# A change to a kernel

A Trainium2 kernel in Tile. Each change is traced through the code before it is run; then its result is given, and at the end why.

## The inputs

From the reference program:

~~~python
D_MODEL = 1024
BATCH = 1
SEQ = 1024
DEPTH = 2
CHUNK = 64
Q_BLOCK = 128
FOX_HEADS = 8
FOX_HEAD_DIM = 64
FOX_WIDTH = FOX_HEADS * FOX_HEAD_DIM
POOL_WINDOWS = (2, 4, 8, 16)
POOL_GROUPS = len(POOL_WINDOWS)
POOL_WIDTH = D_MODEL - FOX_WIDTH
POOL_GROUP_DIM = POOL_WIDTH // POOL_GROUPS
EVEN_IN_WIDTH = 3 * FOX_WIDTH + FOX_HEADS + POOL_WIDTH
LRU_WIDTH = D_MODEL
LRU_HEADS = 4
LRU_HEAD_DIM = LRU_WIDTH // LRU_HEADS
CONV_WIDTH = 4
LRU_C = 8.0
D_FF = -(-8 * D_MODEL // (3 * 256)) * 256
RMS_EPS = 1e-6
DEPTH_2 = 1
MLSTM_HEADS = 4
MLSTM_WIDTH = D_MODEL
MLSTM_HEAD_DIM = MLSTM_WIDTH // MLSTM_HEADS
MLSTM_CHUNK = 128
S5_WIDTH = D_MODEL // 2
S5_GROUP = 16
S5_GROUPS = S5_WIDTH // S5_GROUP
S5_STATE = 64
DT_MIN = 0.001
DT_MAX = 0.1
N_BRANCHES = 2
NORM_EPS = 1e-6
IN_TOTAL = 3 * MLSTM_WIDTH + 2 * MLSTM_HEADS + 2 * S5_WIDTH + N_BRANCHES * D_MODEL
_first_inputs = second_inputs
_narrow_inputs = second_inputs
_drawn_inputs = setup_inputs
def setup_inputs(seed=0):
    out = dict(first_inputs(seed))
    for name, value in second_inputs(seed + 1).items():
        if name != "x":
            out[name + "_2"] = value
    return out
def setup_inputs(seed=0):
    import zlib
    import numpy as np
    out = dict(_drawn_inputs(seed))
    spreads = {}
    factors = {'od_b_a': 22.238, 'od_b_x': 8.0, 'b_i_2': 3.681, 'b_glu_2': 2.885}
    for name, (base, spread) in spreads.items():
        noise = np.random.default_rng([zlib.crc32(name.encode()), seed]).standard_normal(out[name].shape)
        drawn = base * np.exp(spread * noise) if base else spread * noise
        out[name] = __import__('jax').numpy.asarray(drawn.astype(out[name].dtype))
    for name, factor in factors.items():
        out[name] = (out[name] * factor).astype(out[name].dtype)
    return out
~~~

## The kernel

This version passes the check below. Parts that the changes do not touch are left out, as marked.

~~~python
from contextlib import ExitStack
from itertools import chain
import numpy as np
import concourse.bass as bass
import concourse.tile as tile
from concourse import mybir
from concourse._compat import with_exitstack
from concourse.masks import make_identity
F32 = mybir.dt.float32
F32R = mybir.dt.float32r
I32 = mybir.dt.int32
BF16 = mybir.dt.bfloat16
AF = mybir.ActivationFunctionType
ALU = mybir.AluOpType
AX = mybir.AxisListType
PSUM = bass.MemoryType.PSUM
D = 1024
NT = 8
T = 512
NH = 2
FFT = 22
EPS = 1e-6
NEG = -1e30
GATE, UP, DOWN = 0, 22, 0
PI = 3.141592653589793
MAGIC = 12582912.0
def f(ap):
    return ap.bitcast(F32)
class Pair:
    def __init__(self, hi, lo):
        self.t = hi, lo
    def __getitem__(self, key):
        assert key[0] == slice(None)
        t = self.t[key[1]]
        return t[(slice(None),) + key[2:]] if len(key) > 2 else t
class Weights:
    def __init__(self, parts, q=4, k0=0):
        self.parts, self.q, self.k0 = parts, q, k0
    def h(self, k):
        k += self.k0
        return self.parts[k // self.q][:, 0, k % self.q]
    def l(self, k):
        k += self.k0
        return self.parts[k // self.q][:, 1, k % self.q]
    def part(self, k0):
        return Weights(self.parts, self.q, self.k0 + k0)
class Model:
    def __init__(self, ctx, tc, io, slots=27, nt2=18):
        self.tc, self.nc, self.io = tc, tc.nc, io
        nc = self.nc
        P = lambda name, bufs=1, **k: ctx.enter_context(tc.tile_pool(name=name, bufs=bufs, **k))
# ... lines 52 to 57 left out
        self.ident = c.tile([128, 128], F32, name="ident")
        make_identity(nc, self.ident)
        self.ones2 = c.tile([128, 2], F32, name="ones2")
        nc.vector.memset(self.ones2, 1.0)
        self.pv = c.tile([128, io["pv"].shape[1]], F32, name="pvt")
# ... lines 63 to 67 left out
    held, turns = (), 0
    def store(self, dst, t):
        self.held = list(self.held) + [(self.turns + 12, dst, t)]
    def flush(self, upto=1 << 30):
        while self.held and self.held[0][0] <= upto:
            _, dst, t = self.held.pop(0)
            self.nc.sync.dma_start(dst, t)
    def tick(self, n=1):
        self.turns += 1
        self.flush(self.turns)
        for e in list(self.bg):
            e[2] += n * e[1]
            while e[2] >= 1:
                e[2] -= 1
                if next(e[0], self) is self:
                    self.bg.remove(e)
                    break
    spread = 1
    def etick(self, n=1):
        if not self.spread:
            self.tick(n)
    def drain(self, g=None):
        if g is None:
            while self.bg:
                self.tick()
            return
        for _ in g:
            pass
        self.bg = [e for e in self.bg if e[0] is not g]
    def start(self, g, rate=1):
        self.bg = list(self.bg) + [[g, rate, 0]]
        return g
    def setup(self):
        pass
    def col(self, name, k, n=1):
        o = self.io["pvmap"][name] + k
        return self.pv[:, o:o + n]
    def _t(self, shape, dt, tag, bufs, name):
        return self.p.tile(list(shape), dt, tag=tag, bufs=bufs, name=name)
    def t4(self, name, shape=(128, 2, T), dt=F32R):
        return self._t(shape, dt, "t4", self.nslots, name)
    def t2(self, name, shape=(128, T), dt=F32):
        return self._t(shape, dt, "t2", self.nt2, name)
    def pair(self, name):
        return Pair(self.t2(name, dt=F32R), self.t2(name, dt=F32R))
    def small(self, name, shape, dt=F32, bufs=2):
        return self._t(shape, dt, name, bufs, name)
    def ps(self, name, shape=(128, T), dt=F32):
        return self.pp.tile(list(shape), dt, tag="ps", bufs=3, name=name)
    def pa(self, name, shape=(128, T), dt=F32):
        return self.pp.tile(list(shape), dt, tag="pa", bufs=3, name=name)
    def pn(self, name, shape=(128, T), dt=F32):
        return self.pp.tile(list(shape), dt, tag="pn", bufs=2, name=name)
    ahead = 90
    def early(self, n):
        return self.tc.high_priority(offset=n)
    def wraw(self, src):
        nk = src.shape[1]
        with self.early(self.ahead):
            raw = self.p.tile([128, 8, 128], F32, tag="raw", bufs=3, name="raw")[:, :nk]
            self.nc.sync.dma_start(raw, src)
        return raw
    def wsplit(self, raw, first=False):
        nc = self.nc
        nk = raw.shape[1]
        with self.early(self.ahead):
            sp = self.p.tile([128, 2, 4, 128], F32R, tag="wsp", bufs=8, name="wsp")[:, :, :nk]
            if first:
                nc.gpsimd.tensor_scalar(sp[:, 0], raw, 1.0, 0.0, ALU.mult, ALU.add)
            else:
                nc.scalar.activation(sp[:, 0], raw, AF.Copy)
        with self.early(self.ahead):
            nc.vector.tensor_tensor(sp[:, 1], raw, f(sp[:, 0]), ALU.subtract)
        return sp
    def wtile(self, src, first=False):
        raw = self.wraw(src)
        return Weights([self.wsplit(raw[:, k:min(k + 4, src.shape[1])], first) for k in range(0, src.shape[1], 4)])
    def wquad(self, s0, s1, rest=False):
        G = self.nc.gpsimd
# ... lines 147 to 150 left out
        def split(n, raw):
            w[n] = Weights([self.wsplit(raw)], q)
        if not rest:
            split("a11", r0[:, lo])
        with self.early(self.ahead):
            t = self.p.tile([128, 8, 128], F32, tag="wss", bufs=1, name="wss")
            G.tensor_tensor(t[:, lo], r1[:, lo], r1[:, hi], ALU.add)
        with self.early(self.ahead):
            G.tensor_tensor(t[:, hi], t[:, lo], r0[:, lo], ALU.subtract)
        with self.early(self.ahead):
            t4 = self.p.tile([128, 4, 128], F32, tag="ws1", bufs=1, name="ws1")[:, :q]
            G.tensor_tensor(t4, r0[:, hi], t[:, hi], ALU.subtract)
        with self.early(self.ahead):
            G.tensor_tensor(r1[:, lo], r0[:, lo], r1[:, lo], ALU.subtract)
        split("s1", t[:, lo])
# ... lines 166 to 172 left out
    def wpair(self, arr, c, ks=slice(None)):
        return [self.wtile(arr[2 * c + i][:, ks]) for i in range(2)]
    def mm3(self, ps, sp, xs, wk0=0, order=None, part=(0, None), bg=0):
        nc = self.nc
        order = order or range(len(xs))
        for i, k in list(enumerate(order))[slice(*part)]:
            h, l = sp.h(wk0 + k), sp.l(wk0 + k)
            nc.tensor.matmul(ps, h, xs[k][:, 0], start=i == 0, stop=False)
            nc.tensor.matmul(ps, h, xs[k][:, 1], start=False, stop=False)
            nc.tensor.matmul(ps, l, xs[k][:, 0], start=False, stop=i == len(xs) - 1)
            if bg and self.spread:
                self.tick(bg / len(xs))
    def split(self, src, name, scale=1.0, dst=None, low=None):
        nc = self.nc
        t = dst if dst is not None else self.t4(name)
        nc.scalar.activation(t[:, 0], src, AF.Copy, scale=scale)
        if isinstance(scale, float) and scale == 1.0:
            (low or nc.vector).tensor_tensor(t[:, 1], src, f(t[:, 0]), ALU.subtract)
        else:
            nc.vector.scalar_tensor_tensor(t[:, 1], src, scale, f(t[:, 0]), ALU.mult, ALU.subtract)
        return t
    def fetch(self, srcs, ahead=3):
        srcs, q = list(srcs), []
        self.flush()
        for i in range(len(srcs)):
            while len(q) < min(i + 1 + ahead, len(srcs)):
                t = self.t2("xt")
                self.nc.sync.dma_start(t, srcs[len(q)])
                q.append(t)
            yield q[i]
    def sumsq_step(self, acc, src):
        nc = self.nc
        q = self.t2("sq")
        nc.scalar.activation(q, src, AF.Square)
        if acc is not None:
            nc.vector.tensor_tensor(q, q, acc, ALU.add)
        return q
    def colsum(self, ss):
        pst = self.pn("sst")
        ss = ss if isinstance(ss, list) else [ss]
        n = len(ss)
        for i, s in enumerate(ss):
            for b in range(4):
                self.nc.tensor.matmul(pst[:, 2 * b:2 * b + 2], s[:, 128 * b:128 * b + 128], self.ones2, start=n == 1 or i + b == 0, stop=n == 1 or i + b == n + 2)
        return pst
    def rstd(self, ss, inv_n, eps=None, pool=False):
        with self.early(-20):
            return self._rstd(ss, inv_n, eps, pool)
# ... lines 221 to 232 left out
        for _ in range(3):
# ... lines 234 to 242 left out
    def bcast(self, r):
        pb = self.pn("rb")
        for b in range(4):
            self.nc.tensor.transpose(pb[:, 128 * b:128 * b + 128], r[:, b:b + 1].to_broadcast([128, 128]), self.ident)
        return pb
    def norm_steps(self, h, gname, gi, out, keep=None):
        nc = self.nc
        pb = self.bcast(self.r[h])
        for k, t in enumerate(self.fetch(self.x[h][:NT])):
            nc.vector.scalar_tensor_tensor(t, t, self.col(gname, gi * NT + k), pb, ALU.mult, ALU.mult)
            if keep:
                self.store(keep[k], t)
            out.append(self.split(t, "xs", low=nc.vector if k % 2 else nc.gpsimd))
            yield
    def stats_steps(self, h):
        ss = None
        for k in range(NT):
            t = self.t2("xt")
            self.nc.sync.dma_start(t, self.x[h][k])
            ss = self.sumsq_step(ss, t)
            yield
        yield
        self.r[h] = self.rstd(ss, 1.0 / D)
        yield
    def first_loads(self, h, wsrc):
        w, ts = [], []
        for k in range(NT + 2):
            if k in (0, 5, 8, 9):
                w.append(self.wtile(wsrc[len(w)], True))
            if k < NT:
                ts.append(self.t2("xf"))
                self.nc.sync.dma_start(ts[k], self.x[h][k])
        return w, ts
    def first_raw(self, ts, gname, gi):
        nc = self.nc
        out, ss = [], None
# ... lines 279 to 293 left out
    def first_norm(self, ts, rb, gname, gi, out):
        nc = self.nc
        for k in range(NT):
            t = ts[k]
            nc.vector.scalar_tensor_tensor(t, t, self.col(gname, gi * NT + k), rb, ALU.mult, ALU.mult)
            out.append(self.split(t, "xs", low=nc.vector if k % 2 else nc.gpsimd))
            yield
    def finish_steps(self, h, m, ss, gname, gi, dst=None, last=False, pool=False):
# ... lines 302 to 306 left out
        yield
        rs = self.rstd(ss, 1.0 / D)
        yield
        pb = self.bcast(rs)
        s2, new, done = None, dst or self.xres[h], []
        def stored(s2):
            k, t = done.pop()
            nc.sync.dma_start(new[k], t)
            return s2 if dst is not None else self.sumsq_step(s2, t)
        for k in range(NT):
            mf = m[k // 2][:, k % 2]
            nc.vector.scalar_tensor_tensor(mf, mf, self.col(gname, gi * NT + k), pb, ALU.mult, ALU.mult)
            if k or not last:
                t = next(xin)
            (nc.gpsimd if (last or pool) and k % 2 == 0 else nc.vector).tensor_tensor(t, t, mf, ALU.add)
            if last:
                nc.sync.dma_start(new[k], t)
            else:
                if k:
                    s2 = stored(s2)
                done.append((k, t))
            yield
        if not last:
            s2 = stored(s2)
        self.x[h] = new
        if dst is None:
            yield
            self.r[h] = self.rstd(s2, 1.0 / D)
    def finish(self, *a, rate=1, **k):
        self.fin = self.start(self.finish_steps(*a, **k), rate)
    def finished(self):
        self.drain(self.fin)
    def proj_begin(self, w, xs, order, g, n=1):
        out = []
        for c in range(n):
            out.append((self.ps("po"), self.wtile(w[c])))
            for i in range(NT - 1):
                self.mm3(*out[c], xs, order=order, part=(i, i + 1))
                if i % n == 0:
                    next(g, None)
        self.drain(g)
        return out
    def proj_out(self, w, xs, order=None, begun=(), last=False):
        nc = self.nc
        m, ss = [], None
        for c in range(8):
            if c % 2 == 0:
                m.append(self.t4("m", dt=F32))
            mt = m[-1][:, c % 2]
            ps, sp = begun[c] if c < len(begun) else (self.ps("po"), self.wtile(w[c]))
            self.mm3(ps, sp, xs, order=order, part=(-1 if c < len(begun) else 0, None), bg=1)
            if last and c == 7:
                ss = [ss, self.sumsq_step(None, ps)]
            nc.scalar.activation(mt, ps, AF.Copy)
            if not (last and c == 7):
                ss = self.sumsq_step(ss, mt)
        return m, ss
    def sum_steps(self, load, q, B):
        nc = self.nc
        have = "b11" in B
        names = ("b11", "b21", "b22", "t1", "t2", "t3", "t4")
        for n in names:
            B.setdefault(n, [])
        for k in range(q):
            a, b = load(k, 0), load(k, 1)
            yield
            c, d = load(q + k, 0), load(q + k, 1)
            yield
            t = self.t2("s1")
            nc.vector.tensor_tensor(t, b, a, ALU.subtract)
            if not have:
                B["b11"].append(self.split(a, "b11"))
            B["t1"].append(self.split(t, "st1"))
            nc.vector.tensor_tensor(b, d, b, ALU.subtract)
            yield
            B["b22"].append(self.split(d, "b22", low=nc.gpsimd))
            nc.vector.tensor_tensor(d, d, t, ALU.subtract)
            B["t2"].append(self.split(d, "st2"))
            yield
            B["t3"].append(self.split(b, "st3"))
            if not have:
                B["b21"].append(self.split(c, "b21"))
            nc.vector.tensor_tensor(c, c, d, ALU.subtract)
            B["t4"].append(self.split(c, "st4", dst=self.pair("st4") if k == q - 1 else None))
            yield
    def prod(self, ps, w, xs, start, bg):
        nc = self.nc
        n = len(xs)
        for k in range(n):
            h, l = w.h(k), w.l(k)
            nc.tensor.matmul(ps, h, xs[k][:, 0], start=start and k == 0, stop=False, skip_group_check=not start)
            nc.tensor.matmul(ps, h, xs[k][:, 1], start=False, stop=False, skip_group_check=not start)
            nc.tensor.matmul(ps, l, xs[k][:, 0], start=False, stop=k == n - 1, skip_group_check=not start)
            self.tick(bg / n)
    def quad(self, w, B, sink, bank, m1=None, bg=0.3):
        nc = self.nc
        Y, Z, X = bank("qy"), bank("qz"), bank("qx")
        rest = m1 is not None
        cp = lambda o, i: nc.scalar.activation(o, i, AF.Copy)
        if not rest:
            self.prod(Y, w["a11"], B["b11"], True, bg)
            m1 = self.t2("qm1")
            cp(m1, Y)
        self.prod(Z, w["s1"], B["t1"], True, bg)
        v5 = self.t2("qv5")
        cp(v5, Z)
        self.prod(Y, w["s2"], B["t2"], rest, bg)
        u2 = self.t2("qu2")
        if rest:
            nc.vector.tensor_tensor(u2, Y, m1, ALU.add)
        else:
            cp(u2, Y)
        self.prod(Z, w["s4"], B["b22"], False, bg)
        sink(0, 1, Z, u2)
        self.prod(Y, w["s3"], B["t3"], False, bg)
        u3 = self.t2("qu3")
        if rest:
            nc.vector.tensor_tensor(u3, Y, m1, ALU.add)
        else:
            cp(u3, Y)
        nc.gpsimd.tensor_tensor(v5, v5, u3, ALU.add)
        sink(1, 1, v5, None)
        if rest:
            self.prod(X, w["a22"], B["t4"], True, bg)
            sink(1, 0, X, u3)
        else:
            self.prod(X, w["a12"], B["b21"], True, bg)
            sink(0, 0, X, m1)
            self.prod(Y, w["a22"], B["t4"], False, bg)
            sink(1, 0, Y, None)
    def norm_keep(self, h, gname, gi, B, keep):
        nc = self.nc
        pb = self.bcast(self.r[h])
        B["b11"], B["b21"] = [], []
        for k, t in enumerate(self.fetch(self.x[h][:NT])):
            nc.vector.scalar_tensor_tensor(t, t, self.col(gname, gi * NT + k), pb, ALU.mult, ALU.mult)
            self.store(keep[k], t)
            B["b11" if k < NT // 2 else "b21"].append(self.split(t, "xs", low=nc.vector if k % 2 else nc.gpsimd))
            yield
    def ffn_sums(self, gname, gi, B, keep):
        nc = self.nc
        pb = self.bcast(self.r[1])
        got = self.fetch([(keep if h == 0 else self.x[h])[k + j] for k in range(NT // 2) for j in (0, NT // 2) for h in range(2)])
        def load(k, h):
            t = next(got)
            if h:
                nc.vector.scalar_tensor_tensor(t, t, self.col(gname, gi * NT + k), pb, ALU.mult, ALU.mult)
            return t
        yield from self.sum_steps(load, NT // 2, B)
    def ffn_first(self, l, j, B, st):
        nc, io = self.nc, self.io
        xs = B["b11"] + B["b21"]
        ps, w = [], []
        for i, a in enumerate((io["wg"], io["wu"])):
            w.append(self.wtile(a[l, j]))
            ps.append(self.ps("pf"))
            self.prod(ps[i], w[i], xs[:4], True, 1)
            m1 = self.t2("m1")
            nc.scalar.activation(m1, ps[i], AF.Copy)
            self.store(self.m1d[j + i], m1)
        for i in range(2):
            self.prod(ps[i], w[i].part(4), xs[4:], False, 1)
            if i == 0:
                th = self.t2("th")
                nc.scalar.activation(th, ps[0], AF.Tanh, scale=0.5)
                nc.vector.scalar_tensor_tensor(th, th, 1.0, ps[0], ALU.add, ALU.mult)
        nc.vector.tensor_tensor(th, th, ps[1], ALU.mult)
        self.store(self.hidd[0][j], th)
    def ffn_quad(self, l, j, B, rest):
        nc, io = self.nc, self.io
        g = {}
        def whole(a, b):
            if b is None:
                return a
            t = self.t2("qt")
            nc.vector.tensor_tensor(t, a, b, ALU.add)
            return t
        def gate(i, h, a, b):
            a = whole(a, b)
            t = g[i, h] = self.t2("th")
            nc.scalar.activation(t, a, AF.Tanh, scale=0.5)
            nc.vector.scalar_tensor_tensor(t, t, 1.0, a, ALU.add, ALU.mult)
        def up(i, h, a, b):
            t = g[i, h]
            nc.vector.tensor_tensor(t, whole(a, b), t, ALU.mult)
            self.store(self.hidd[h][j + i], t)
        for i, (a, sink) in enumerate(((io["wg"], gate), (io["wu"], up))):
            m1 = None
            if rest:
                m1 = self.t2("m1")
                self.flush()
                nc.sync.dma_start(m1, self.m1d[j + i])
            self.quad(self.wquad(a[l, j], a[l, j + 1], rest), B, sink, self.pa if i else self.ps, m1)
    def hid_steps(self, h, out):
        for t in self.fetch(self.hidd[h]):
            out.append(self.split(t, "hid", 0.5))
            yield
    def ffn_down(self, l, h, hid, n0=0):
        nc = self.nc
        m, ss = [], None
        for c in range(8):
            if c % 2 == 0:
                m.append(self.t4("m", dt=F32))
            mt = m[-1][:, c % 2]
            ps = self.ps("pd")
            for k0 in range(0, FFT, 8):
                n = min(8, FFT - k0)
                sp = self.wtile(self.io["wd"][l, c][:, k0:k0 + n])
                for k in range(n):
                    h_, l_, x = sp.h(k), sp.l(k), hid[k0 + k]
                    nc.tensor.matmul(ps, h_, x[:, 0], start=k0 + k == 0, stop=False)
                    nc.tensor.matmul(ps, h_, x[:, 1], start=False, stop=False)
                    nc.tensor.matmul(ps, l_, x[:, 0], start=False, stop=k0 + k == FFT - 1)
                    self.tick(1 / 8)
            nc.scalar.activation(mt, ps, AF.Copy)
            ss = self.sumsq_step(ss, mt)
        return m, ss
    def ffn(self, l, B, keep, pre, hook, beside, F, done=0):
        self.ahead = 90
        n = FFT // 2
        for j in range(n - F + done, n):
            if j == n - F + done + 3:
                self.finished()
                nb = self.start(self.ffn_sums(*pre, B, keep), 5.2 / (F - done - 3))
            self.ffn_first(l, 2 * j, B, None)
        self.drain(nb)
        self.ahead = 150
        hid = [], []
        for j in range(n):
            if j == n - 1:
                nb = self.start(self.hid_steps(0, hid[0]), 3.0)
            self.ffn_quad(l, 2 * j, B, j >= n - F)
        self.flush()
        self.drain(nb)
        self.ahead = 90
        bg = self.start(*beside)
        m, ss = self.ffn_down(l, 0, hid[0])
        hid[0].clear()
        nb = self.start(self.hid_steps(1, hid[1]), 3.0)
        self.drain(nb)
        self.finish(0, m, ss, "ffn_post_g", l)
        nb = self.start(chain(self.after(self.fin), hook()), 1.0)
        m, ss = self.ffn_down(l, 1, hid[1])
        self.drain(nb)
        self.drain(bg)
        self.finish(1, m, ss, "ffn_post_g", l, rate=1 if l else 0.85)
    def after(self, g):
        while any(e[0] is g for e in self.bg):
            yield
    def log1p_exp(self, x, shape):
        nc = self.nc
        e = self.small("lpe", shape)
        nc.vector.scalar_tensor_tensor(e, x, -1.0, x, ALU.mult, ALU.max)
        nc.scalar.activation(e, e, AF.Exp, scale=-1.0)
        z = self.small("lpz", shape)
        nc.vector.tensor_scalar(z, e, 2.0, None, ALU.add)
        nc.vector.reciprocal(z, z)
        nc.vector.tensor_tensor(z, z, e, ALU.mult)
        u = self.small("lpu", shape)
        nc.vector.tensor_tensor(u, z, z, ALU.mult)
        p = self.small("lpp", shape)
        nc.vector.tensor_scalar(p, u, 1.0 / 19, None, ALU.mult)
        for c in (17, 15, 13, 11, 9, 7, 5, 3):
            nc.vector.scalar_tensor_tensor(p, p, 1.0 / c, u, ALU.add, ALU.mult)
        nc.vector.scalar_tensor_tensor(p, p, 1.0, z, ALU.add, ALU.mult)
        nc.vector.tensor_scalar(p, p, 2.0, None, ALU.mult)
        return p
    def setup_l1(self):
        nc, c = self.nc, self.cp
        lam = self.col("od_lam", 0, NT)
        sp = self.log1p_exp(lam, [128, NT])
        neg = self.small("sln", [128, NT])
        nc.vector.tensor_scalar(neg, lam, -1.0, 0.0, ALU.mult, ALU.max)
        self.sp4 = c.tile([128, NT], F32, name="sp4")
        self.nsp4 = c.tile([128, NT], F32, name="nsp4")
        self.hba = c.tile([128, NT], F32, name="hba")
        self.hbx = c.tile([128, NT], F32, name="hbx")
        nc.vector.tensor_tensor(neg, neg, sp, ALU.add)
        nc.vector.tensor_scalar(self.sp4, neg, 4.0, None, ALU.mult)
        nc.vector.tensor_scalar(self.nsp4, neg, -4.0, None, ALU.mult)
        nc.vector.tensor_scalar(self.hba, self.col("od_b_a", 0, NT), 0.5, None, ALU.mult)
        nc.vector.tensor_scalar(self.hbx, self.col("od_b_x", 0, NT), 0.5, None, ALU.mult)
        self.l1_halo = c.tile([128, NT, 3], F32, name="l1h")
        self.l1_carry = c.tile([128, NT], F32, name="l1c")
    def conv4(self, ps, wname, bname, k, halo, first, last, name):
        nc = self.nc
        w = lambda i: self.col(wname, i * NT + k)
        y = self.t2(name)
        nc.scalar.activation(y, ps, AF.Identity, scale=w(3), bias=self.col(bname, k))
        for i in range(3):
            s = 3 - i
            nc.vector.scalar_tensor_tensor(y[:, s:], ps[:, :T - s], w(i), y[:, s:], ALU.mult, ALU.add)
            if not first:
                nc.vector.scalar_tensor_tensor(y[:, :s], halo[:, i:], w(i), y[:, :s], ALU.mult, ALU.add)
        if not last:
            nc.vector.tensor_copy(halo, ps[:, T - 3:])
        return y
    def gelu2(self, ps, name, shape=(128, T)):
        nc = self.nc
        t = self.t2(name, shape)
        nc.scalar.activation(t, ps, AF.Square)
        nc.gpsimd.tensor_scalar(t, t, 0.044715, 1.0, ALU.mult, ALU.add)
        nc.vector.tensor_tensor(t, t, ps, ALU.mult)
        nc.scalar.activation(t, t, AF.Tanh, scale=0.7978845608028654)
        nc.vector.scalar_tensor_tensor(t, t, 1.0, ps, ALU.add, ALU.mult)
        return t
    def odd_conv(self, xs, h, hd, st):
        st["xc"], st["xcs"] = [], []
        for i, sp in enumerate(self.wpair(self.io["od_in"], 4 + hd)):
            k = 2 * hd + i
            ps = self.ps("pxr")
            self.mm3(ps, sp, xs, bg=1)
            y = self.conv4(ps, "od_conv_w", "od_conv_b", k, self.l1_halo[:, k], h == 0, h == NH - 1, "xc")
            st["xc"].append(y)
            st["xcs"].append(self.split(y, "xcs"))
            self.etick()
    def odd_gate(self, xs, hd, st):
        st["gl"] = []
        for sp in self.wpair(self.io["od_in"], hd):
            pg = self.ps("pg")
            self.mm3(pg, sp, xs, bg=1)
            st["gl"].append(self.gelu2(pg, "gl"))
            self.etick()
    def odd_rec(self, h, hd, st, out):
        nc = self.nc
        xc, xcs = st["xc"], st["xcs"]
        wax = self.wpair(self.io["od_ax"], hd)
        e = self.t4("re", dt=F32)
        a, ty = [], []
        for i in range(2):
            k = 2 * hd + i
            pr = self.pa("pr")
            self.mm3(pr, wax[i], xcs, wk0=0, bg=0.5)
            a.append(self.t2("ra"))
            nc.scalar.activation(a[i], pr, AF.Tanh, scale=0.5, bias=self.hba[:, k:k + 1])
            s4, n4 = self.sp4[:, k:k + 1], self.nsp4[:, k:k + 1]
            ty.append(self.t2("rt"))
            nc.scalar.activation(ty[i], a[i], AF.Tanh, scale=s4, bias=s4)
            nc.scalar.activation(a[i], a[i], AF.Exp, scale=n4, bias=n4)
            nc.scalar.activation(e[:, i], a[i], AF.Square)
            nc.vector.scalar_tensor_tensor(e[:, i], e[:, i], 1.0, ty[i], ALU.add, ALU.mult)
            pi = self.pa("pi")
            self.mm3(pi, wax[i], xcs, wk0=2, bg=0.5)
            nc.scalar.activation(ty[i], pi, AF.Tanh, scale=0.5, bias=self.hbx[:, k:k + 1])
            nc.vector.scalar_tensor_tensor(ty[i], ty[i], 1.0, xc[i], ALU.add, ALU.mult)
            self.etick()
        nc.scalar.activation(e, e, AF.Sqrt, scale=0.0625)
        for i in range(2):
            k = 2 * hd + i
            nc.vector.tensor_tensor(ty[i], ty[i], e[:, i], ALU.mult)
            nc.vector.tensor_tensor_scan(a[i], a[i], ty[i], 0.0 if h == 0 else self.l1_carry[:, k:k + 1], ALU.mult, ALU.add)
            if h < NH - 1:
                nc.vector.tensor_copy(self.l1_carry[:, k:k + 1], a[i][:, T - 1:])
            t = st["gl"][i]
            nc.vector.tensor_tensor(t, t, a[i], ALU.mult)
            out.append(self.split(t, "yo", low=nc.gpsimd))
    def setup_l0(self):
        nc, c = self.nc, self.cp
        self.ident_bf = c.tile([128, 128], BF16, name="ident_bf")
        nc.vector.tensor_copy(self.ident_bf, self.ident)
        self.twice = c.tile([16, 8], F32, name="twice")
        nc.vector.tensor_tensor(self.twice, self.ident[:16, 0:8], self.ident[:16, 8:16], ALU.add)
        self.mt = c.tile([128, 512], BF16, name="mask_t")
        nc.vector.memset(self.mt, 0.0)
        ms = self.t2("mask_f", [128, 128])
        nc.vector.memset(ms, 0.0)
        nc.gpsimd.affine_select(ms, ms, pattern=[[-1, 128]], compare_op=ALU.is_ge, fill=NEG, base=0, channel_multiplier=1)
        nc.vector.tensor_copy(self.mt[:, 384:], ms)
        ms = self.t2("mask_f", [128, 128])
        nc.vector.memset(ms, 0.0)
        nc.gpsimd.affine_select(ms, ms, pattern=[[1, 128]], compare_op=ALU.is_ge, fill=NEG, base=0, channel_multiplier=-1)
        self.ms = c.tile([128, 128], BF16, name="mask_s")
        nc.vector.tensor_copy(self.ms, ms)
        self.pcnt = c.tile([128, 4, 16], F32, name="pcnt")
        for g in range(4):
            w = 2 << g
            for t in range(w):
                nc.gpsimd.memset(self.pcnt[:, g, t:t + 1], 1.0 / (t + 1))
        self.phalo = c.tile([128, 4, 16], F32, name="phalo")
        self.sums = c.tile([33, T], F32, name="sums")
        nc.vector.memset(self.sums, 0.0)
        self.f_carry = c.tile([8, 1], F32, name="f_carry")
        self.kvd = [[[self.dp.tile([128, 512 if i == 3 else 1024], F32, name=f"kvd{h}_{g}_{i}") for i in range(4)] for g in range(4)] for h in range(NH - 1)]
        self.xsd = [self.dp.tile([128, NT, 2, T], F32, name=f"xsd{h}") for h in range(NH)]
        self.cd = self.dp.tile([8, 2, NH * T], F32, name="cd")
    def xs_store(self, xs, h):
        for k in range(NT):
            self.nc.sync.dma_start(self.xsd[h][:, k], f(xs[k]))
    def xs_load(self, h):
        out = []
        for k in range(NT):
            t = self.t4("xs")
            self.nc.sync.dma_start(f(t), self.xsd[h][:, k])
            out.append(t)
        return out
    def wcols(self, src, name, nk=8, n=8):
        nc = self.nc
        raw = self.small(name + "r", [128, nk, n])
        nc.sync.dma_start(raw, src)
        sp = self.small(name, [128, nk, 2, n], F32R)
        nc.scalar.activation(sp[:, :, 0], raw, AF.Copy)
        nc.vector.tensor_tensor(sp[:, :, 1], raw, f(sp[:, :, 0]), ALU.subtract)
        return sp
    def log_sigmoid(self, x, shape):
        nc = self.nc
        l = self.log1p_exp(x, shape)
        nc.vector.scalar_tensor_tensor(l, x, 0.0, l, ALU.min, ALU.subtract)
        return l
    def rows8(self, xs, w, bias):
        nc = self.nc
        sp = self.wcols(w, "w8")
        pf = self.pn("pf")
        for k in range(NT):
            h = sp[:, k].rearrange("p l n -> p (l n)")
            nc.tensor.matmul(pf[:16], h, xs[k][:, 0], start=k == 0, stop=False)
            nc.tensor.matmul(pf[:16], h, xs[k][:, 1], start=False, stop=k == NT - 1)
        fs = self.t2("fs")
        nc.scalar.activation(fs[:16], pf[:16], AF.Identity, bias=bias)
        pt = self.pn("pft")
        for b in range(4):
            nc.tensor.matmul(pt[:, 8 * b:8 * b + 8], fs[:16, 128 * b:128 * b + 128], self.twice, start=True, stop=True)
        x = self.small("fx", [128, 32])
        nc.vector.tensor_copy(x, pt[:, :32])
        return x
    def forget(self, xs, h):
        nc = self.nc
        x = self.rows8(xs, self.io["ev_f"], self.col("ev_b_f", 0)[:16])
        lf = self.log_sigmoid(x, [128, 32])
        yield
        pc = self.pn("pc")
        for b in range(4):
            nc.tensor.transpose(pc[:8, 128 * b:128 * b + 128], lf[:, 8 * b:8 * b + 8], self.ident)
        cs = self.t2("cs")
        nc.vector.tensor_tensor_scan(cs[:8], self.ones2[:8, :1].to_broadcast([8, T]), pc[:8], 0.0 if h == 0 else self.f_carry, ALU.mult, ALU.add)
        if h < NH - 1:
# ... lines 742 to 747 left out
    def attn_proj(self, xs, g, ws=None, rb=None):
        nc, io = self.nc, self.io
        def unit(i, name):
            ps = self.ps(name)
            self.mm3(ps, ws[i] if ws else self.wtile(io["ev_in"][(4, 0, 8)[i] + g]), xs, bg=1)
            if rb is None:
                return ps
            t = self.t2("un")
            nc.vector.tensor_tensor(t, ps, rb, ALU.mult)
            return t
        ps = unit(0, "pk")
        K, Q = [], []
# ... lines 760 to 769 left out
        ps = unit(1, "pq")
# ... lines 771 to 780 left out
        ps = unit(2, "pv")
# ... lines 782 to 788 left out
    def flat(i, t):
        return f(t).rearrange("p a b -> p (a b)" if i < 2 else "p a l d -> p (a l d)" if i == 2 else "p a d -> p (a d)")
    def vtiles(self):
        return [self.t4("v", [128, 8, 2, 64]), self.t2("vlo", [128, 8, 64], F32R)]
    def attn_load(self, g, h):
        KV = []
        for hh in range(h):
            t = [self.t4("kl"), self.t4("kl")] + self.vtiles()
            for i in range(4):
                self.nc.sync.dma_start(self.flat(i, t[i]), self.kvd[hh][g][i])
            KV.append((t[:2], t[2:]))
        return KV
    def attn(self, g, h, qkv, KV, out):
# ... lines 802 to 818 left out
        def top(e, b):
            mx = mxs[e]
            for ch in range(h + 1):
# ... lines 822 to 826 left out
                else:
                    junk = self.small("junk", [128, T], BF16, bufs=1)
                    nc.vector.tensor_tensor_reduce(out=junk[:, :w], in0=pm[:, :w], in1=self.mt[:, T - w:], op0=ALU.add, op1=ALU.max,
                                                   scale=1.0, scalar=NEG, accum_out=mx[:, ch, b:b + 1])
            if b < 3:
# ... lines 832 to 844 left out
        of = self.t2("of")
        for e in range(2):
            po, todo = self.pn("pout"), []
            def weigh(j, t0, P, v, a):
                vh, vl = (t[:, a] for t in v)
                vh = vh.rearrange("p a d -> p (a d)")
                nc.tensor.matmul(po[:, t0:], vh, P[:, 0], start=j == 0, stop=False)
                nc.tensor.matmul(po[:64, t0:], vl, P[:, 0], start=False, stop=False)
                nc.tensor.matmul(po[:, t0:], vh, P[:, 1], start=False, stop=j == n - 1)
            for j in range(n):
# ... lines 855 to 866 left out
                P = self.t4("P")[:, :, :w]
# ... lines 868 to 879 left out
        yield
        pd = self.pn("sd", [128, 4, 2])
        for b in range(4):
            nc.tensor.matmul(pd[:, b], self.sums[:, 128 * b:128 * b + 128], self.ident[:33, 0:33:32], start=True, stop=True)
        den = self.small("aden", [128, 8])
        nc.vector.reciprocal(den, pd.rearrange("p b e -> p (b e)"))
        wide = self.t2("adw", [128, 8, 64])
        nc.vector.tensor_copy(wide, den.unsqueeze(2).to_broadcast([128, 8, 64]))
# ... lines 888 to 895 left out
    def pool_in(self, xs, h, g, w0=None, rb=None):
        nc, io = self.nc, self.io
        w = 2 << g
        ps = self.ps("pu")
        self.mm3(ps, w0 or self.wtile(io["ev_in"][12 + g]), xs, bg=1)
        u = self.t4("u", [128, T + 16], F32)
        if h == 0:
# ... lines 903 to 919 left out
        def done():
            if h == 0:
                nc.vector.tensor_tensor(s[:, 16:16 + w], s[:, 16:16 + w], self.pcnt[:, g, :w], ALU.mult)
                nc.vector.tensor_scalar(s[:, 16 + w:], s[:, 16 + w:], 1.0 / w, None, ALU.mult)
                nc.vector.tensor_tensor(s[:, 16:], s[:, 16:], u[:, 16:], ALU.subtract)
            else:
                nc.vector.scalar_tensor_tensor(s[:, 16:], s[:, 16:], 1.0 / w, u[:, 16:], ALU.mult, ALU.subtract)
            return self.split(s[:, 16:], "pl")
        return done
    def pool_out(self, pls, out):
        nc = self.nc
        pw = self.wtile(self.io["ev_pw"])
        for g in range(4):
            pp = self.pa("pp")
            self.mm3(pp, pw, [pls[g]], wk0=g)
            out[4 + g] = self.split(pp, "pout", self.col("ev_pool_scale", g))
            yield
    TA = 20.0
    def layer0(self, emit, side):
        nc, io = self.nc, self.io
# ... lines 940 to 957 left out
        for h in range(NH):
            y, pls = [None] * NT, [None if h else pl0] + [None] * 3
            for g in range(4):
                if g < 3:
                    self.drain(prev)
                KV = self.attn_load(g, h)
# ... lines 964 to 999 left out
    def setup_b2(self):
        nc, c = self.nc, self.cp
        self.hskip = c.tile([128, NT], F32, name="hskip")
        self.hhg = c.tile([128, NT], F32, name="hhg")
        self.hbglu = c.tile([128, 4], F32, name="hbglu")
        for t, n, w in ((self.hskip, "skip_a_2", 8), (self.hhg, "head_g_2", 8), (self.hbglu, "b_glu_2", 4)):
            nc.vector.tensor_scalar(t, self.col(n, 0, w), 0.5, None, ALU.mult)
        self.c_halo = c.tile([128, NT, 3], F32, name="c_halo")
        self.m_carry = c.tile([4, 1], F32, name="m_carry")
        self.ncol = c.tile([128, 4, 2, 2], F32, name="ncol")
        self.halfpi = c.tile([128, 1], F32, name="halfpi")
# ... lines 1011 to 1023 left out
        self.rho4 = c.tile([128, 16], F32, name="rho4")
    def exp_acc(self, x):
        nc = self.nc
        S = [128, 16]
# ... lines 1028 to 1047 left out
    def cmul(self, o, a, b, tmp, eng=None):
        e = eng or self.nc.vector
        e.tensor_tensor(tmp[0], a[0], b[0], ALU.mult)
        e.tensor_tensor(tmp[1], a[1], b[1], ALU.mult)
        e.tensor_tensor(tmp[0], tmp[0], tmp[1], ALU.subtract)
        e.tensor_tensor(tmp[1], a[0], b[1], ALU.mult)
        e.tensor_tensor(o[1], a[1], b[0], ALU.mult)
        e.tensor_tensor(o[1], o[1], tmp[1], ALU.add)
        e.tensor_copy(o[0], tmp[0])
    def s5_tables(self):
        nc, io = self.nc, self.io
        S = [128, 16]
        V, G = nc.vector, nc.gpsimd
# ... lines 1061 to 1064 left out
        def sm(n):
            i = self.s5n[n] = len(self.s5n)
            return big[i // 32][:, i % 32]
        lr, li, ld = (self.col(n, 0, 16) for n in ("s5_lr", "s5_li", "s5_ld"))
        dt = yield from self.exp_acc(ld)
        t0, t1 = sm("t0"), sm("t1")
        V.tensor_tensor(t0, lr, dt, ALU.mult)
        yield
        mag = yield from self.exp_acc(t0)
        yield
        ang = sm("ang")
        V.tensor_tensor(ang, li, dt, ALU.mult)
        V.tensor_scalar(t0, ang, 1.0 / (2 * PI), MAGIC, ALU.mult, ALU.add)
        V.tensor_scalar(t0, t0, MAGIC, None, ALU.subtract)
# ... lines 1079 to 1100 left out
        E = [(et[:, 2 * k], et[:, 2 * k + 1]) for k in range(8)]
# ... lines 1102 to 1133 left out
        R = self.p.tile([128, 2, 2, 256], F32, tag="wss", bufs=1, name="s5R")
        tp = self.p.tile([128, 2, 2, 128], F32, tag="ws1", bufs=1, name="s5rt")
        for g0 in range(0, 16, 2):
# ... lines 1137 to 1153 left out
            yield
        for t, d in zip(big, self.s5c):
            nc.sync.dma_start(d, t)
    def s5_tables2(self):
        nc, io = self.nc, self.io
        V, G = nc.vector, nc.gpsimd
        big = [self.t2("s5c", [128, 32, 16]) for _ in range(2)]
        for t, d in zip(big, self.s5c):
            nc.sync.dma_start(t, d)
        at = lambda n: big[self.s5n[n] // 32][:, self.s5n[n] % 32]
# ... lines 1164 to 1176 left out
        GT = 4
        bc = lambda t, g0: t[:, g0:g0 + GT].unsqueeze(2).to_broadcast([128, GT, 16])
        for g0 in range(0, 16, GT):
            B = self.t2("s5B", [128, 4, GT, 16])
            nc.sync.dma_start(B, io["s5_bc"][:, :, g0:g0 + GT])
            W = self.t2("s5W", [128, 2, GT, 4, 16])
            X = [self.t2("s5E", [128, GT, 5, 16]) for _ in range(2)]
# ... lines 1184 to 1234 left out
    def s5_in(self, xs, h):
        nc, io = self.nc, self.io
        for c in range(2):
            for i, sp in enumerate(self.wpair(io["w2_in"], 12 + c)):
                ps = self.ps("pub")
                self.mm3(ps, sp, xs, bg=3)
                v = ps.rearrange("p (b j) -> p j b", j=4)
                u = self.t4("ub", [128, 2, 4, 128])
                nc.scalar.activation(u[:, 0], v, AF.Copy)
                nc.vector.tensor_tensor(u[:, 1], v, f(u[:, 0]), ALU.subtract)
                nc.sync.dma_start(self.ubd[2 * c + i][:, :, :, 128 * h:128 * h + 128], f(u))
                self.etick(3)
    def s5_main(self):
        nc = self.nc
        V, G = nc.vector, nc.gpsimd
        for gt in range(16):
            k, q = gt // 4, 32 * (gt % 4)
            UW = self.t4("s5UW", [128, 2, 512])
            U = UW[:, 0].rearrange("p (l b) -> p l b", l=2)
            W = UW[:, 1].rearrange("p (c l m) -> p c l m", c=2, l=2)
            RM = self.t4("s5RM", [128, 2, 2, 256], F32)
# ... lines 1256 to 1287 left out
            OK = self.t4("s5OK", [128, 2, 512])
            O = OK[:, 0].rearrange("p (c l m) -> p c l m", c=2, l=2)
            K = OK[:, 1, :256].rearrange("p (l m) -> p l m", l=2)
# ... lines 1291 to 1308 left out
    def mgates(self, xs, h):
        nc = self.nc
        V = nc.vector
# ... lines 1312 to 1327 left out
        A = self.t2("mA")
        V.tensor_tensor(A[:4], pi[:4], cb[:4], ALU.subtract)
        M = self.t2("mM")
# ... lines 1331 to 1355 left out
        for i, sp in enumerate(self.wpair(self.io["w2_in"], hd)):
# ... lines 1357 to 1370 left out
    def mout(self, xs, hd, st):
        st["o"] = []
        for sp in self.wpair(self.io["w2_in"], 8 + hd):
            ps = self.ps("mpo")
            self.mm3(ps, sp, xs, bg=1)
            th = self.t2("mto")
            self.nc.scalar.activation(th, ps, AF.Tanh, scale=0.5)
            st["o"].append(th)
            self.etick()
    def mz(self, xs, hd, st):
        st["z"] = []
        for sp in self.wpair(self.io["w2_in"], 4 + hd):
            ps = self.ps("mpz")
            self.mm3(ps, sp, xs, bg=1)
            th = self.t2("mtz")
            self.nc.scalar.activation(th, ps, AF.Tanh, scale=0.5)
            self.nc.vector.scalar_tensor_tensor(th, th, 1.0, ps, ALU.add, ALU.mult)
            st["z"].append(th)
            self.etick()
    def mattn(self, h, hd, st):
        nc, io = self.nc, self.io
# ... lines 1392 to 1397 left out
        if h:
# ... lines 1399 to 1401 left out
            C = self.t4("mC", [128, 2, 2, 256])
# ... lines 1403 to 1428 left out
        def turned(src, p, name):
            pt = self.pa(name, [128, 2, 256])
            for b in range(2):
                for i in range(2):
                    s = 256 * p + 128 * b
                    nc.tensor.transpose(pt[:, b, 128 * i:128 * i + 128], src[i][:, s:s + 128], self.ident)
            return pt
# ... lines 1436 to 1482 left out
        if not h:
            C = self.t4("mCw", [128, 2, 2, 256])
# ... lines 1485 to 1501 left out
        hn, ss = [], None
        for d in range(2):
# ... lines 1504 to 1518 left out
            hn.append(t)
            ss = self.sumsq_step(ss, t)
            yield
        pd = self.pn("mpd", [128, 4, 2])
        for b in range(4):
            s = slice(128 * b, 128 * b + 128)
            mm(pd[:, b], acc[:, s], self.ones2, start=True, stop=True)
        w = self.small("mw", [128, 4])
        nc.scalar.activation(w, pd[:, :, 0], AF.Abs)
        V.tensor_tensor(w, w, em[:, :, hd], ALU.max)
        V.tensor_tensor(w, w, w, ALU.mult)
# ... lines 1530 to 1544 left out
        def sink(i, h, a, b):
            if b is not None:
                t = self.t2("qt")
                nc.vector.tensor_tensor(t, a, b, ALU.add)
                a = t
            t = self.t2("lt")
            nc.scalar.activation(t, a, AF.Tanh, scale=0.5)
            if c < 32:
                nc.vector.scalar_tensor_tensor(t, t, 1.0, a, ALU.add, ALU.mult)
            self.store(self.lated[h][c + i], t)
        return sink
    def late_firsts(self, cs, xs):
        nc = self.nc
        ps, w = [], []
        for c in cs:
            w.append(self.wtile(self.io["w2_in"][c]))
            ps.append(self.ps("pl"))
            self.prod(ps[-1], w[-1], xs[:4], True, 1)
            m1 = self.t2("m1")
            nc.scalar.activation(m1, ps[-1], AF.Copy)
            self.store(self.m1l[c], m1)
        for c, p, v in zip(cs, ps, w):
            self.prod(p, v.part(4), xs[4:], False, 1)
            self.late_sink(c)(0, 0, p, None)
    def late_rest(self, c, B):
        m1 = self.t2("m1")
        self.flush()
        self.nc.sync.dma_start(m1, self.m1l[c])
        w = self.io["w2_in"]
        self.quad(self.wquad(w[c], w[c + 1], True), B, self.late_sink(c), self.pa if c % 4 else self.ps, m1)
    def late(self, c, h):
        t = self.t2("lu")
        self.nc.sync.dma_start(t, self.lated[h][c])
        return t
# ... lines 1579 to 1594 left out
    def merge(self, h, prep, yn, ys, oa):
        nc, io = self.nc, self.io
        V = nc.vector
# ... lines 1598 to 1612 left out
        for c in range(4):
            pr = [self.late(32 + 2 * c + i, h) for i in range(2)]
            for t, sp in zip(pr, self.wpair(io["w2_ao"], c)):
                pa = self.ps("pya")
                self.mm3(pa, sp, oa, bg=0.5)
# ... lines 1618 to 1628 left out
    TH = 19.0
    def block2(self, xsA, norm, dst):
        io = self.io
# ... lines 1632 to 1665 left out
        B = {"b11": x0[:4], "b21": x0[4:]}
# ... lines 1667 to 1671 left out
        self.drain()
        self.ahead = 150
        pre = [[], [], []], [[], [], []]
        for c in range(28, 48, 2):
# ... lines 1676 to 1678 left out
        self.drain(nb)
        self.ahead = 90
        nb = self.start(self.merge_prep(1, *pre[1]), 2)
        mg = self.merge(1, nb, *pre[1])
        nb = self.start(self.merge_prep(0, *pre[0]), 2.5)
        m, ss = self.proj_out(io["w2_o"], mg)
# ... lines 1685 to 1687 left out
        m, ss = self.proj_out(io["w2_o"], mg, last=True)
# ... lines 1689 to 1691 left out
    def run(self, out):
        io = self.io
# ... lines 1694 to 1696 left out
        B, keep = [{}, {}], [[self.dp.tile([128, T], F32, name=f"keep{l}_{k}") for k in range(NT)] for l in range(2)]
        self.hidd = [[self.dp.tile([128, T], F32, name=f"hidd{h}_{j}") for j in range(FFT)] for h in range(NH)]
        self.kept = [[self.dp.tile([128, T], F32, name=f"kept{h}_{k}") for k in range(NT)] for h in range(NH)]
        self.lated = [{c: self.dp.tile([128, T], F32, name=f"lated{h}_{c}") for c in range(28, 48)} for h in range(NH)]
        self.m1l = {c: self.dp.tile([128, T], F32, name=f"m1l{c}") for c in range(28, 48, 2)}
        self.m1d = [self.dp.tile([128, T], F32, name=f"m1d{j}") for j in range(FFT)]
        def side():
            nb = self.start(self.norm_keep(0, "ffn_pre_g", 0, B[0], keep[0]))
            self.tick(1)
            self.drain(nb)
            self.ffn_first(0, FFT - 18, B[0], None)
        def hook(gname, gi, keep=None):
            def steps():
                xs[0] = []
                yield from self.norm_steps(0, gname, gi, xs[0], keep)
            return steps
        self.ahead = 90
        self.layer0(lambda h, *m: self.finish(h, *m, "mix_post_g", 0, rate=1 + 0.25 * h, pool=h == 1), side)
        self.ffn(0, B[0], keep[0], ("ffn_pre_g", 0), hook("mix_pre_g", 1), (self.s5_tables(), 2.6), 9, 1)
        self.ahead = 90
        y, st = [[], []], {}
        for h in range(NH):
# ... lines 1719 to 1736 left out
        self.drain(nb)
        self.ahead = 90
        self.ffn(1, B[1], keep[1], ("ffn_pre_g", 1), hook("norm_pre_g_2", 0, self.kept[0]), (self.s5_tables2(), 2.6), 9)
        self.ahead = 90
        self.block2(xs[0], lambda o: self.norm_steps(1, "norm_pre_g_2", 0, o, self.kept[1]), part(out))
@with_exitstack
def tile_model(ctx: ExitStack, tc: tile.TileContext, io, out):
    net = Model(ctx, tc, io)
    net.setup_l0()
    net.run(out)
def _blocks(w, c=128):
    k, n = w.shape
    return np.ascontiguousarray(w.reshape(k // 128, 128, n // c, c).transpose(2, 1, 0, 3))
def _pack(vecs):
    cols, m, o = [], {}, 0
    for name, v in vecs:
        a = np.asarray(v).reshape(-1, 128).T
        cols.append(a); m[name] = o; o += a.shape[1]
    return np.ascontiguousarray(np.concatenate(cols, 1)), m
def _layout(i):
# ... lines 1757 to 1759 left out
    V = [(n, a[n]) for n in ("mix_pre_g", "mix_post_g", "ffn_pre_g", "ffn_post_g", "ev_pool_scale", "od_conv_w", "od_conv_b", "od_b_a", "od_b_x", "od_lam",
# ... lines 1761 to 1765 left out
    cols = {"s5_lr": sl(a["lam_re_2"][0]), "s5_li": sl(a["lam_im_2"][0]), "s5_ld": sl(np.repeat(a["log_dt_2"][0][:, None], 64, 1)),
            "s5_d": np.tile(a["D_skip_2"][0].reshape(16, 32).T, (4, 1))}
# ... lines 1768 to 1770 left out
    st = np.stack
    o["wg"] = st([_blocks(w) for w in a["ffn_w_gate"]]); o["wu"] = st([_blocks(w) for w in a["ffn_w_up"]]); o["wd"] = st([_blocks(w) for w in a["ffn_w_down"]])
    e = a["ev_w_in"][0]
    o["ev_in"] = _blocks(np.concatenate([e[:, :1536], e[:, 1544:]], 1)); o["ev_f"] = _blocks(e[:, 1536:1544], 8)[0]
# ... lines 1775 to 1783 left out
def kernel(**inputs):
# ... lines 1785 to 1789 left out
    arrays, io = {}, {"pvmap": pvmap}
    for name, a in lay.items():
        arrays[f"in_{name}_dram"] = a
        io[name] = nc.dram_tensor(f"in_{name}_dram", a.shape, mybir.dt.from_np(a.dtype), kind="ExternalInput").ap()
    out = nc.dram_tensor("out_0_dram", (D, NH * T), F32, kind="ExternalOutput").ap()
# ... lines 1795 to 1799 left out
~~~

## The check

Each version is built for the chip and then run in the instruction-level simulator with its race detector on. The run must end, and the outputs must be finite and agree with the reference within bounds. A version can fail by a data race, a semaphore race, a deadlock, NaN or inf, wrong values, a read of memory that it has not written, or a refusal by the build. The simulator fills memory that was never written with NaN and refuses most reads of bytes that still belong to an earlier tile. Tile gives a tile its slot at its first write; tiles of one tag take their slots in the order in which the code first writes them, while other ready work may be reordered; a deadlock over slots is found when the kernel is built.

## Change 1, to the kernel above

~~~diff
--- before.py
+++ after.py
@@ -504,22 +504,23 @@
     def ffn_down(self, l, h, hid, n0=0):
         nc = self.nc
         m, ss = [], None
-        for c in range(8):
-            if c % 2 == 0:
-                m.append(self.t4("m", dt=F32))
-            mt = m[-1][:, c % 2]
-            ps = self.ps("pd")
+        for c in range(0, 8, 2):
+            m.append(self.t4("m", dt=F32))
+            ps = [self.ps("pd") for _ in range(2)]
             for k0 in range(0, FFT, 8):
                 n = min(8, FFT - k0)
-                sp = self.wtile(self.io["wd"][l, c][:, k0:k0 + n])
+                sp = [self.wtile(self.io["wd"][l, c + i][:, k0:k0 + n]) for i in range(2)]
                 for k in range(n):
-                    h_, l_, x = sp.h(k), sp.l(k), hid[k0 + k]
-                    nc.tensor.matmul(ps, h_, x[:, 0], start=k0 + k == 0, stop=False)
-                    nc.tensor.matmul(ps, h_, x[:, 1], start=False, stop=False)
-                    nc.tensor.matmul(ps, l_, x[:, 0], start=False, stop=k0 + k == FFT - 1)
-                    self.tick(1 / 8)
-            nc.scalar.activation(mt, ps, AF.Copy)
-            ss = self.sumsq_step(ss, mt)
+                    x = hid[k0 + k]
+                    for p, w in zip(ps, sp):
+                        h_, l_ = w.h(k), w.l(k)
+                        nc.tensor.matmul(p, h_, x[:, 0], start=k0 + k == 0, stop=False)
+                        nc.tensor.matmul(p, h_, x[:, 1], start=False, stop=False)
+                        nc.tensor.matmul(p, l_, x[:, 0], start=False, stop=k0 + k == FFT - 1)
+                    self.tick(2 / 8)
+            for i in range(2):
+                nc.scalar.activation(m[-1][:, i], ps[i], AF.Copy)
+                ss = self.sumsq_step(ss, m[-1][:, i])
         return m, ss
     def ffn(self, l, B, keep, pre, hook, beside, F, done=0):
         self.ahead = 90
@@ -538,7 +539,7 @@
             self.ffn_quad(l, 2 * j, B, j >= n - F)
         self.flush()
         self.drain(nb)
-        self.ahead = 90
+        self.ahead = 50
         bg = self.start(*beside)
         m, ss = self.ffn_down(l, 0, hid[0])
         hid[0].clear()
~~~

### Trace

1. The diff, in order.
   - `ffn_down`: the loop becomes four trips over column pairs, `for c in range(0, 8, 2)`. Tags touched: `t4` (the `m` tile), `t2` (the `sq` tile of each `sumsq_step`), `ps` (3 slots, now two tiles per trip), `raw` (3) and `wsp` (8), with two `wtile` calls per `k0`.
   - Inner loop: both columns are multiplied for each `k`, then one `self.tick(2 / 8)` replaces two ticks of 1/8.
   - Evacuation: both copies into `m[-1][:, i]` and both `sumsq_step` calls now follow the whole pair.
   - `ffn`: `self.ahead` goes from 90 to 50 before the down projections.

2. Indices and values. The pairs are c = 0,1; 2,3; 4,5; 6,7, and `wd[l, c + i]` covers 0 to 7. For `k0` = 0, 8, 16, `n` is 8, 8, 6. Each PSUM tile gets `start` at k0+k = 0 and `stop` at 21 on its low product. The column lands in `m[c // 2][:, i]`, the place that `finish_steps` reads as `m[k // 2][:, k % 2]`. The sums of squares run in the same column order. The arithmetic is unchanged.

3. PSUM groups. Could interleaved groups clear each other's written-bits? A `[128, 512]` F32 tile is 2048 bytes, one whole bank, so `ps[0]` and `ps[1]` sit in different banks. The Trainium skill's PSUM page limits the clearing by a group's first matmul to the bank it writes and its quadrants, so the two open groups do not meet.

4. Weight tags. Per `k0` the two `wtile` calls make 2 `raw` tiles and 4 `wsp` tiles (for n = 6, parts of 4 and 2 each). The raw tiles are read only by their splits, and 4 live `wsp` tiles fit in 8 slots with the next group's 4 beside them. In code order every `wsp` tile of a group precedes its readers, and the readers of older groups precede it. No cycle arises here.

5. `ps` slots over a call. With slots p0, p1, p2 free at the start: c=0→p0, c=1→p1; c=2→p2, c=3→p0 after c=0 is copied; c=4→p1, c=5→p2; c=6→p0 after c=3 is copied; c=7→p1 only after c=4 is copied. So the last column needs the copy of c=4, which is also the first write of the third `m` tile. Question: can that tile always get a `t4` slot?

6. The `t4` budget in the second call, `ffn_down(l, 1, hid[1])`. `hid_steps` makes FFT = 22 tiles through `split` with no `dst`, hence 22 `t4` tiles. Each is read by every column, so each is released only after a matmul of c=7. `Model` is built with its default `slots=27`; the assignment of `nslots` is in left-out lines, but `t4` uses `self.nslots` as its bufs. At most 27 − 22 = 5 slots remain for everything else. Half 0's four `m` tiles take four of them until `finish_steps` has used them.

7. What else enters `t4` during that call? Before it, `self.finish(0, ...)` starts `fin` at rate 1, and `nb` starts `chain(self.after(self.fin), hook())` at rate 1. After `fin`, the hook runs `norm_steps`, and each of its steps makes one `xs` tile by `split(t, "xs", ...)`. These go into `xs[0]`, for use after the FFN, so they are not released inside the call.

8. Steps of `fin`. The printed yields are one, one after `rstd`, eight in the loop, and one before the last `rstd` because `dst is None`: 11. It is exhausted at the 12th `next`. Lines 302 to 306 are left out and could hold a yield. `fin` precedes `nb` in `self.bg`, so in that same tick `after` finds it gone and `norm_steps` emits xs0. Step 13 emits xs1, 14 xs2, 15 xs3, 16 xs4.

9. Before the change: each column has 22 ticks of 1/8, or 2.75 steps. The third `m` tile was first written after c=4, at 5 × 2.75 = 13.75, so after step 13. The code order of first writes was m1 (2.75), m2 (8.25), xs0, xs1, m3: exactly the five non-hid slots once half 0's tiles are released. Later `xs` tiles and m4 waited for hid releases. There c=4 was already copied, so c=7 had a bank and could release them. This resolves why that form builds.

10. After the change: a pair has 22 ticks of 0.25, or 5.5 steps. m1 is written at 5.5, m2 at 11, m3 at 16.5. Sixteen steps have run by then, so the order of first writes in `t4` is m1, m2, xs0, xs1, xs2, xs3, xs4, m3. Half 0's four `m` tiles are gone by the end of `fin`, so the five slots go to m1, m2, xs0, xs1, xs2. xs3 has none, and m3 stands behind it in the tag's order.

11. Can any slot come free? m1 and m2 are read by the later `finish(1, ...)`, and xs0 to xs2 by the work after the FFN. A hid tile comes free only when c=7 has read it, for instance `hid[0]` after c=7's k=0 products. By step 5, c=7 needs p1, which is held by c=4 until its copy into m3. m3 needs a `t4` slot behind xs3. The cycle is m3 → hid release → c=7 matmul → bank of c=4 → copy into m3. It closes.

12. Sensitivity. One hidden yield in `fin` gives 4 `xs` tiles before m3, and two give 3; with m1, m2 and m3 that is 7 or 6 against 5, so the cycle remains. Three hidden yields would avoid it. Any `t4` tile held by `s5_tables` would tighten it. Engine reordering does not help, since first writes within a tag keep code order.

13. First call, `ffn_down(l, 0, hid[0])`. The running background is `beside`, whose lines are partly left out. No hook or `finish` from this FFN runs yet, so its 22 hid tiles plus four `m` tiles make 26 of 27. The printed lines show no block there.

14. `ahead = 50`. It only lowers the priority offset in `early`; it alters no dependency or slot count, so it affects speed alone.

15. Weighing. Values, PSUM groups and weight slots close. The moved first write of the third `m` tile puts it behind too many `xs` tiles while the last column's bank depends on it. With the printed yields this holds on every schedule, and it would be found while the kernel is built, as a deadlock over slots. The remaining doubt is hidden yields and the unseen `nslots` line.

Verdict before the run: it deadlocks (chance of passing: 9 in 100).

### Result

The version deadlocked.

~~~text
DeadlockException: Deadlock detected!
Tile xs_10708 (needed by I-10709, InstActivation from kernel.py::188) is waiting for a slot of tag 't4' of pool 'work' (bufs=27); all of that tag's slots are held by hid_9706, hid_9711, hid_9716, hid_9721, hid_9726, hid_9731, hid_9736, hid_9741, hid_9746, hid_9751, hid_9756, hid_9761, hid_9766, hid_9771, hid_9776, hid_9781, hid_9786, hid_9791, hid_9796, hid_9799, hid_9802, hid_9805, m_10175, m_9808, xs_10586, xs_10632, xs_10662.
Tile pd_10733 (needed by I-10753, InstMatmult from kernel.py::517) is waiting for a slot of tag 'ps' of pool 'psum' (bufs=3); all of that tag's slots are held by pd_10483, pd_10484, pd_10732.
Tile wsp_10950 (needed by I-10951, InstActivation from kernel.py::138) is waiting for a slot of tag 'wsp' (without tag= or offset=, a tile's tag is its name) of pool 'work' (bufs=8); all of that tag's slots are held by wsp_10744, wsp_10747, wsp_10818, wsp_10821, wsp_10890, wsp_10893, wsp_10942, wsp_10945.
Tile raw_11121 (needed by I-11122, InstDMACopy from kernel.py::128) is waiting for a slot of tag 'raw' (without tag= or offset=, a tile's tag is its name) of pool 'work' (bufs=3); all of that tag's slots are held by raw_10948, raw_11024, raw_11032.
If the tiles on a line above must be live at the same time, raise bufs= for their tag or give some of them another tag.
  line 1796, in kernel: with tile.TileContext(nc) as tc:
~~~

## Trying a fix

Step 10 found this: xs_10708 lacks a t4 slot behind 22 hid, two m and three xs tiles; pd_10483 and pd_10484 await m3, so pd_10733 waits. At most two xs may precede m3; slowing the hook preserves column pairs and ahead = 50.

~~~diff
--- before.py
+++ after.py
@@ -547,5 +547,5 @@
         self.drain(nb)
         self.finish(0, m, ss, "ffn_post_g", l)
-        nb = self.start(chain(self.after(self.fin), hook()), 1.0)
+        nb = self.start(chain(self.after(self.fin), hook()), 0.5)
         m, ss = self.ffn_down(l, 1, hid[1])
         self.drain(nb)
~~~

Only 24 numbers separate xs_10708 from pd_10732, so the fourth xs likely falls at step 16 and the first at 13. At rate 0.5 the hook then emits at 14 and 16; m3 follows at 16.5 as the fifth tile beside 22 hid tiles. The margin is zero, but later xs tiles can take released hid slots. Tiles left for drain(nb) and the t2 order are the remaining risk. Chance of passing: 84 in 100.

The patched version passed the check.

The run confirms that the hook at rate 0.5 removes the slot deadlock; the emissions at 14 and 16 are counted from the message's ids, not shown, since lines 302 to 306 of `finish_steps` are left out, and the patched version was not run on a chip. The patch cures the fault and keeps column pairs and `ahead = 50`. By that count three of eight `xs` tiles fall to `drain(nb)`. Writing `m` early in each pair's trip is another place, untested.

## Why change 1 failed

The rule is the one stated with the check: tiles of one tag are first written in code order. A later tile of the tag cannot overtake a waiting one, even if its write would release the work that frees the slots. Before the change, column 4 ended at 5 × 2.75 = 13.75, with one `xs` tile ahead of the third `m` tile; four slots beside the `hid` tiles sufficed.

On a chip. The build stops while the instructions are being ordered, so no program exists and nothing reaches a chip.

The trace in hindsight. The forecast was right. Steps 5, 6, 10 and 11 reached the cycle whose waits for `t4` and `ps` slots the message prints.

Step 8, "exhausted at the 12th `next`", is one early. The ids place `xs_10586` at the third pair's eighth tick, step 13, so lines 302 to 306 likely hold one yield, the case step 12 allowed. "Step 13 emits xs1" should be xs0, and steps 14 to 16 emit xs1 to xs3.

Step 9's order, "xs0, xs1, m3", becomes xs0, m3, xs1: only one `xs` comes before 13.75. Step 10's "xs4, m3" should be xs3, m3, with four `xs` tiles ahead.

The message settles the doubt over `nslots` (bufs=27), and its ids bear on the one over hidden yields. Steps 6, 8 and 12 touched left-out lines and said so. The patched version's pass agrees with the corrected count, which puts two `xs` tiles before the third `m` tile.

To carry over. When a loop is regrouped around background `tick` steps that allocate from the same tag, recount the order of first writes in that tag. Check whether a tile now pushed back is needed to free something, here a PSUM bank, for which the work that releases the tag's slots waits.
